# A change to a kernel

A Trainium2 kernel in Tile for eight cores. Each change is traced through the code before it is run; then its result is given, and at the end why.

## The reference

~~~python
import jax, jax.numpy as jnp
from jax import lax
import numpy as np
D_MODEL = 1024
BATCH = 1
SEQ = 1024
DEPTH = 2
CHUNK = 64
Q_BLOCK = 2 * CHUNK
N_MIXERS = 2
CONV_WIDTH = 3
MIX_WIDTH = D_MODEL
SB_HEADS = 16
SB_HEAD_DIM = MIX_WIDTH // SB_HEADS
N_MEM = 256
MEM_HEADS = 4
MEM_HEAD_DIM = 128
MEM_WIDTH = MEM_HEADS * MEM_HEAD_DIM
IN_WIDTH = 3 * MIX_WIDTH + MEM_WIDTH
OUT_WIDTH = MIX_WIDTH + MEM_WIDTH
D_FF = -(-(8 * D_MODEL) // (3 * 256)) * 256
N_CONV_LAYERS = (DEPTH + N_MIXERS - 1) // N_MIXERS
EPS = 1e-6
kernel_name = "hybrid_shortconv_stickbreaking_memxattn"
def rmsnorm(x, g):
    xf = x.astype(jnp.float32)
    y = xf * lax.rsqrt(jnp.mean(xf * xf, axis=-1, keepdims=True) + EPS)
    return (y * g.astype(jnp.float32)).astype(x.dtype)
def short_conv_mixer(b_gate, c_gate, u, w_conv):
    y = c_gate * u
    y = lax.conv_general_dilated(
        y, w_conv[:, None, :].astype(y.dtype),
        window_strides=(1,),
        padding=[(CONV_WIDTH - 1, 0)],
        dimension_numbers=("NWC", "WIO", "NWC"),
        feature_group_count=y.shape[-1])
    return b_gate * y
def stick_breaking_attention(q, k, v):
    b, h, s, dh = q.shape
    n_blk = s // Q_BLOCK
    scale = dh ** -0.5
    kf = k.astype(jnp.float32)
    vf = v.astype(jnp.float32)
    q_blocks = q.astype(jnp.float32).reshape(b, h, n_blk, Q_BLOCK, dh).transpose(2, 0, 1, 3, 4)
    key_pos = jnp.arange(s)
    def block(args):
        qb, t0 = args
        t = t0 + jnp.arange(Q_BLOCK)
        mask = key_pos[None, :] < t[:, None]
        z = jnp.einsum("bhqd,bhkd->bhqk", qb, kf) * scale
        log_keep = jnp.where(mask, jax.nn.log_sigmoid(-z), 0.0)
        later = lax.cumsum(log_keep, axis=3, reverse=True) - log_keep
        log_a = jax.nn.log_sigmoid(z) + later
        a = jnp.where(mask, jnp.exp(log_a), 0.0)
        return jnp.einsum("bhqk,bhkd->bhqd", a, vf)
    out = lax.map(block, (q_blocks, jnp.arange(n_blk) * Q_BLOCK))
    return out.transpose(1, 2, 0, 3, 4).reshape(b, h, s, dh).astype(q.dtype)
def memory_cross_attention(q, mem_kv, g_q, g_k):
    b, s, _ = q.shape
    m = mem_kv.shape[1]
    k, v = jnp.split(mem_kv, 2, axis=-1)
    qh = rmsnorm(q.reshape(b, s, MEM_HEADS, MEM_HEAD_DIM), g_q)
    kh = rmsnorm(k.reshape(b, m, MEM_HEADS, MEM_HEAD_DIM), g_k)
    vh = v.reshape(b, m, MEM_HEADS, MEM_HEAD_DIM)
    scores = jnp.einsum("bshd,bmhd->bhsm", qh, kh).astype(jnp.float32) * (MEM_HEAD_DIM ** -0.5)
    p = jax.nn.softmax(scores, axis=-1).astype(vh.dtype)
    o = jnp.einsum("bhsm,bmhd->bshd", p, vh)
    return o.reshape(b, s, MEM_WIDTH)
def setup_float32(seed: int = 0) -> dict:
    key = jax.random.key(0)
    ks = jax.random.split(key, 13)
    f32 = jnp.float32
    x = jax.random.normal(ks[0], (BATCH, SEQ, D_MODEL), f32)
    mem = jax.random.normal(ks[1], (BATCH, N_MEM, D_MODEL), f32)
    w_in = jax.random.normal(ks[2], (DEPTH, D_MODEL, IN_WIDTH), f32) * D_MODEL ** -0.5
    w_out = jax.random.normal(ks[3], (DEPTH, OUT_WIDTH, D_MODEL), f32) * OUT_WIDTH ** -0.5
    w_mem_kv = jax.random.normal(ks[4], (DEPTH, D_MODEL, 2 * MEM_WIDTH), f32) * D_MODEL ** -0.5
    w_conv = jax.random.normal(ks[5], (N_CONV_LAYERS, CONV_WIDTH, MIX_WIDTH), f32) * CONV_WIDTH ** -0.5
    w_ffn_in = jax.random.normal(ks[6], (DEPTH, D_MODEL, 2 * D_FF), f32) * D_MODEL ** -0.5
    w_ffn_out = jax.random.normal(ks[7], (DEPTH, D_FF, D_MODEL), f32) * D_FF ** -0.5
    g_mix = 1.0 + 0.02 * jax.random.normal(ks[8], (DEPTH, D_MODEL), f32)
    g_mem = 1.0 + 0.02 * jax.random.normal(ks[9], (DEPTH, D_MODEL), f32)
    g_ffn = 1.0 + 0.02 * jax.random.normal(ks[10], (DEPTH, D_MODEL), f32)
    g_q = 1.0 + 0.02 * jax.random.normal(ks[11], (DEPTH, MEM_HEAD_DIM), f32)
    g_k = 1.0 + 0.02 * jax.random.normal(ks[12], (DEPTH, MEM_HEAD_DIM), f32)
    return {"x": x, "mem": mem, "w_in": w_in, "w_out": w_out, "w_mem_kv": w_mem_kv,
            "w_conv": w_conv, "w_ffn_in": w_ffn_in, "w_ffn_out": w_ffn_out,
            "g_mix": g_mix, "g_mem": g_mem, "g_ffn": g_ffn, "g_q": g_q, "g_k": g_k}
def reference_float32(x, mem, w_in, w_out, w_mem_kv, w_conv, w_ffn_in, w_ffn_out,
              g_mix, g_mem, g_ffn, g_q, g_k):
    b, s, _ = x.shape
    for i in range(DEPTH):
        h = rmsnorm(x, g_mix[i])
        proj = h @ w_in[i]
        p0, p1, p2 = jnp.split(proj[..., :3 * MIX_WIDTH], 3, axis=-1)
        q_mem = proj[..., 3 * MIX_WIDTH:]
        if i % N_MIXERS == 0:
            mixed = short_conv_mixer(p0, p1, p2, w_conv[i // N_MIXERS])
        else:
            def heads(t):
                return t.reshape(b, s, SB_HEADS, SB_HEAD_DIM).transpose(0, 2, 1, 3)
            o = stick_breaking_attention(heads(p0), heads(p1), heads(p2))
            mixed = o.transpose(0, 2, 1, 3).reshape(b, s, MIX_WIDTH)
        mem_kv = rmsnorm(mem, g_mem[i]) @ w_mem_kv[i]
        mem_out = memory_cross_attention(q_mem, mem_kv, g_q[i], g_k[i])
        x = x + jnp.concatenate([mixed, mem_out], axis=-1) @ w_out[i]
        h = rmsnorm(x, g_ffn[i])
        gate, up = jnp.split(h @ w_ffn_in[i], 2, axis=-1)
        x = x + (jax.nn.silu(gate) * up) @ w_ffn_out[i]
    return x
_drawn_inputs = setup_float32
def setup_float32(seed=0):
    import zlib
    import numpy as np
    out = dict(_drawn_inputs(seed))
    spreads = {}
    factors = {'g_mem': 8.0, 'g_ffn': 3.366, 'g_q': 8.0, 'g_k': 8.0}
    for name, (base, spread) in spreads.items():
        noise = np.random.default_rng([zlib.crc32(name.encode()), seed]).standard_normal(out[name].shape)
        drawn = base * np.exp(spread * noise) if base else spread * noise
        out[name] = __import__('jax').numpy.asarray(drawn.astype(out[name].dtype))
    for name, factor in factors.items():
        out[name] = (out[name] * factor).astype(out[name].dtype)
    return out
def setup_inputs():
    return {k: jnp.asarray(v).astype(jnp.bfloat16) for k, v in setup_float32(0).items()}
def reference(**inputs):
    out = reference_float32(**{k: v.astype(jnp.float32) for k, v in inputs.items()})
    return jax.tree.map(lambda v: v.astype(jnp.bfloat16), out)
~~~

## The kernel

This version passes the check below. Parts that the changes do not touch are left out, as marked.

~~~python
from concourse import mybir
import concourse.bass as bass
BF = mybir.dt.bfloat16
F32 = mybir.dt.float32
I32 = mybir.dt.int32
AF = mybir.ActivationFunctionType
ALU = mybir.AluOpType
AX = mybir.AxisListType
ALL = ("core_a", "core_b", "hbm")
EPS = 1e-6
NEG = -1e30
def input_shard_spec():
# ... lines 13 to 17 left out
def kernel(tc, ins, outs):
    nc = tc.nc
    x, mem = ins["x"][0], ins["mem"][0]
    out = outs[0][0]
    pid = nc.partition_id()
    par = pid % 2
# ... lines 24 to 26 left out
    dv, ac, pe, gp, sp = nc.vector, nc.scalar, nc.tensor, nc.gpsimd, nc.sync
    with tc.sbuf_pool(name="wts", bufs=1) as wp, \
# ... lines 29 to 31 left out
        def acc(name="acc"):
            return pp.tile([128, 512], F32, name=name, tag="acc", bufs=5)
        def small(shape, dt, name="sm"):
            return pp.tile(shape, dt, name=name, tag="sm", bufs=3)
        xrt = ap.tile([128, 16, 512], BF, name="xrt")
        xr = [xrt[:, 8 * h:8 * h + 8, :] for h in range(2)]
        xv = xrt[:].rearrange("p a b -> p (a b)").rearrange("p (R k f) -> p R k f", R=8, k=8)
        x1 = [ap.tile([128, 8, 512], BF, name=f"x1{h}") for h in range(2)]
        hb = [[ap.tile([128, 8, 512], BF, name=f"hb{h}{t}") for t in range(3)] for h in range(2)]
        mx = [hb[h][0] for h in range(2)]
        mo = [hb[h][1][:].rearrange("p a b -> p (a b)").rearrange("p (t r f) -> p t r f", t=2, r=8) for h in range(2)]
        ssx = ap.tile([128, 8], F32, name="ssx")
        ssr = [[ap.tile([128, 8, 4], F32, name=f"ssr{h}{i}") for i in range(3)] for h in range(2)]
        def flat(t, lo, n):
            return t[:, lo:lo + n, :].rearrange("p a b -> p (a b)")
        identf = ap.tile([128, 128], F32, name="identf")
        ident = ap.tile([128, 128], BF, name="ident")
# ... lines 49 to 51 left out
        onesb = ap.tile([128, 1], BF, name="onesb")
        c128 = ap.tile([128, 1], F32, name="c128")
        for t in (ident, identf):
            dv.memset(t[:], 0.0)
            gp.affine_select(t[:], t[:], pattern=[[-1, 128]], compare_op=ALU.not_equal, fill=1.0, base=0, channel_multiplier=1)
        dv.memset(negm[:], 0.0)
# ... lines 58 to 71 stand in the diff
        nsem = [0]
        def bcast(dst, src, pattern, mode="repeat"):
            s = cc.sems[nsem[0]]
# ... lines 75 to 92 stand in the diff
            raw = wk.tile([128, 8, 256], BF, name="kvraw", tag="kvraw", bufs=1)
            if after is not None:
                gate(raw, after)
            for s in range(2):
                sp.dma_start(
# ... lines 98 to 119 stand in the diff
                gate(t, after)
            sp.dma_start(out=t[:], in_=ins["w_out"][l].rearrange("(k p) n -> p k n", p=128))
            return t
        def load_f1(l, after=None):
            t = wp.tile([128, 8, 768], BF, name="wf1", tag="wf1")
            if after is not None:
                gate(t, after)
            for s in range(2):
                sp.dma_start(out=t[:, :, s * 256:(s + 1) * 256],
                             in_=ins["w_ffn_in"][l][:, bass.ds(pid * 256 + s * 2816, 256)].rearrange("(k p) n -> p k n", p=128))
            for s in range(2):
                sp.dma_start(out=t[:, :, 512 + s * 128:640 + s * 128],
                             in_=ins["w_ffn_in"][l][:, bass.ds(ch2 * 128 + s * 2816, 128)].rearrange("(k p) n -> p k n", p=128))
            return t
        def load_f2(l, after=None):
            t = wp.tile([128, 22, 128], BF, name="wf2", tag="wf2")
            if after is not None:
# ... lines 137 to 169 stand in the diff
            ps = acc("warm")
            for _ in range(n):
                pe.matmul(ps[:], wz[:, 0:128], wz[:], start=True, stop=True)
        warm(7)
# ... lines 174 to 180 stand in the diff
                pe.transpose(tp[:, k, :], memn[:, t, k * 128:(k + 1) * 128], ident[:])
            dv.tensor_copy(memT[:, :, t * 128:(t + 1) * 128], tp[:])
        def fold_tiles():
            return [wk.tile([128, 8, 256], BF, name=n, tag=n, bufs=1) for n in ("kvhi", "kvlo")]
        def fold_lo(l, raw, hi, lo, k):
            dv.scalar_tensor_tensor(lo[:, k, :], in0=raw[:, k, :], scalar=gmemf[:, l, k:k + 1], in1=hi[:, k, :], op0=ALU.mult, op1=ALU.subtract)
        def mem_kv(l, fold):
            vh = ap.tile([128, 2, 128], BF, name=f"vh{l}")
            vl = ap.tile([128, 2, 128], BF, name=f"vl{l}") if l == 0 else None
            khT = ap.tile([128, 256], F32, name=f"khT{l}")
# ... lines 191 to 217 stand in the diff
                dv.tensor_scalar(kn[:], pss[t][:, 0:128], rk[:, t:t + 1], None, op0=ALU.mult)
                kns.append(kn)
            yield
            for t in range(2):
                tp = small([128, 128], F32, "tpk")
                pe.transpose(tp[:], kns[t][:], identf[:])
                dv.tensor_scalar(khT[:, t * 128:(t + 1) * 128], tp[:], gqk[:, l:l + 1], None, op0=ALU.mult)
            yield
        xo = [ap.tile([128, 512], F32, name=f"xo{h}") for h in range(2)]
        xog = [ap.tile([128, 512], F32, name=f"xog{h}") for h in range(2)]
        def split_cols(cols):
            hl = wk.tile([128, 2, 4], BF, name="hl", tag="hl", bufs=2)
            dv.tensor_copy(hl[:, 0, :], cols[:, 0:4])
            dv.tensor_tensor(hl[:, 1, :], cols[:, 0:4], hl[:, 0, :], op=ALU.subtract)
            return hl
        def spread_hl(hl, name):
            ps = small([128, 512], F32, "spr")
            for t in range(4):
                for i in range(2):
                    pe.matmul(ps[:, t * 128:(t + 1) * 128], hl[:, i, t:t + 1].to_broadcast([128, 128]), ident[:],
                              start=i == 0, stop=i == 1)
            b = wk.tile([128, 512], F32, name=name, tag="rb", bufs=3)
            ac.copy(b[:], ps[:])
# ... lines 241 to 259 stand in the diff
            return [xq[:, k, :] for k in range(8)]
        def qproj(ws, xq):
            q = acc("q")
            n = 0
            for w in ws:
                for k in range(8):
# ... lines 266 to 271 stand in the diff
            sq = wk.tile([128, 256], F32, name="sqq", tag="sqq", bufs=1)
# ... lines 273 to 279 stand in the diff
                pe.matmul(mp[:, t:t + 1], sq[:, t * 128:(t + 1) * 128], c128[:], start=True, stop=True)
            s = small([128, 2, 256], F32, "sc")
            for t in range(2):
# ... lines 283 to 290 stand in the diff
            dv.scalar_tensor_tensor(nb[:], in0=mxs[:], scalar=-1.0, in1=rq[:], op0=ALU.mult, op1=ALU.mult)
            p32 = wk.tile([128, 2, 256], F32, name="p32", tag="p32", bufs=1)
            sm = wk.tile([128, 2], F32, name="sm", tag="smx", bufs=2)
            for t in range(2):
                ac.activation(p32[:, t, :], s[:, t, :], AF.Exp, bias=nb[:, t:t + 1], scale=rq[:, t:t + 1], accum_out=sm[:, t:t + 1])
            yield
            rs = wk.tile([128, 2], F32, name="rs", tag="rs", bufs=2)
            dv.reciprocal(rs[:], sm[:])
            pb = wk.tile([128, 2, 256], BF, name="pb", tag="pb", bufs=1)
            for t in range(2):
                dv.tensor_scalar(pb[:, t, :], p32[:, t, :], rs[:, t:t + 1], None, op0=ALU.mult)
            yield
            tp = small([128, 2, 256], BF, "tpp")
            for t in range(2):
                for j in range(2):
                    pe.transpose(tp[:, j, t * 128:(t + 1) * 128], pb[:, t, j * 128:(j + 1) * 128], ident[:])
            pT = wk.tile([128, 2, 256], BF, name="pT", tag="pT", bufs=1)
# ... lines 308 to 329 stand in the diff
                pe.matmul(ps[:], w[:, k, s * 128:(s + 1) * 128], rhs(h, k), start=k == 0, stop=k == 7)
            return ps
        def from_x0(h, k):
            return xv[:, 4 * h:4 * h + 4, k, :]
        def from_xr(h, k):
            return xr[h][:, k, :]
        def from_x1(h, k):
            return x1[h][:, k, :]
        def outproj(l, h, cell):
            ps = cell["ps"] = acc()
# ... lines 340 to 347 left out
        def residual(h, cell, gi, gnext, dst, i):
            ps = cell["ps"]
            snd = wk.tile([128, 512], BF, name="snd", tag="snd", bufs=2)
            dv.scalar_tensor_tensor(snd[:], in0=ps[:], scalar=gf[:, gi:gi + 1], in1=xog[h][:], op0=ALU.mult, op1=ALU.add)
            bcast(dst[h][:], snd[:], "R p f -> S p R f")
            dv.tensor_tensor(xo[h][:], ps[:], xo[h][:], op=ALU.add)
            sq = wk.tile([128, 512], BF, name="sq", tag="sq", bufs=2)
            ac.activation(sq[:], xo[h][:], AF.Square)
            if gnext is not None:
                ac.activation(xog[h][:], xo[h][:], AF.Copy, scale=gf[:, gnext:gnext + 1])
            yield
            mp = small([128, 4], F32, "ssp")
            for t in range(4):
                pe.matmul(mp[:, t:t + 1], sq[:, t * 128:(t + 1) * 128], onesb[:], start=True, stop=True)
            s4 = wk.tile([128, 4], F32, name="s4", tag="s4", bufs=2)
            dv.tensor_copy(s4[:], mp[:])
            bcast(ssr[h][i][:], s4[:], "R p f -> S p R f")
            yield
        rbs = {}
        def ffn_in(l, h, i):
            cols = [(0, 2), (1, 3), (4, 5)]
            for t in range(3):
# ... lines 370 to 375 left out
                g1 = wk.tile([128, 512], F32, name="g1", tag="g1", bufs=2)
# ... lines 377 to 379 left out
                u1 = wk.tile([128, 512], F32, name="u1", tag="u1", bufs=2)
                dv.tensor_tensor(u1[:], u[:], rb[:], op=ALU.mult)
                hh = wk.tile([128, 512], BF, name="hh", tag="hh", bufs=3)
# ... lines 383 to 385 left out
        def ffn_out(l, h, cell, c0=0, c1=512):
            ps = cell["ps"] = acc()
            parts = [(2 * r + t, t, r) for t in range(2) for r in range(8)] + [(16 + r, 2, r) for r in range(6)]
            for n, (c, t, r) in enumerate(parts):
                if n in (8, 16):
                    yield
                pe.matmul(ps[:, 0:c1 - c0], wf2[l][:, c, :], hb[h][t][:, r, c0:c1], start=n == 0, stop=n == 21)
            yield
        def run(g, n=None):
            i = 0
            for _ in g:
                i += 1
                if i == n:
# ... lines 399 to 430 stand in the diff
            pe.transpose(tp[:, k, :], xown[:, k * 128:(k + 1) * 128], ident[:])
        dv.tensor_copy(xs[:, 0:4, :], tp[:, 0:4, :])
# ... lines 433 to 545 stand in the diff
        load_q(1, wq1[:])
        next(g_kv1)
        fa = ffn_in(0, 0, 0)
        next(fa)
        next(rbb)
        run(fa)
        wout.append(load_out(1, after=xo[1][:, 0:1]))
        fb = ffn_in(0, 1, 0)
# ... lines 554 to 560 stand in the diff
        run(fb)
        ob = ffn_out(0, 1, cb)
        qp = wk.tile([128, 2, 512], BF, name="qp", tag="kvhi", bufs=1)
        kTt = wk.tile([128, 2, 512], BF, name="kT", tag="kvlo", bufs=1)
        vvt = wk.tile([128, 2, 8, 128], BF, name="vv", tag="kvraw", bufs=1)
        gp.memset(vvt[:], 0.0)
# ... lines 567 to 569 left out
        def in1(h):
# ... lines 571 to 573 left out
            qs = proj(h, win1, 0, from_xr)
            m, r = recv_stats(h, 1)
            rb = spread(r, f"rb_1{h}")
# ... lines 577 to 595 left out
        def attn(h):
# ... lines 597 to 602 left out
                extra = wk.tile([128, 4, 512], BF, name="extra", tag="extra", bufs=1)
# ... lines 604 to 639 left out
            for n, (a, j) in enumerate(units):
# ... lines 641 to 653 left out
                if n % 2:
                    yield
            for n in (2 * nj - 2, 2 * nj - 1):
                av(n)
            mt = wk.tile([128, 512], BF, name="mt", tag="mt", bufs=2)
            dv.tensor_copy(mt[:], o[:])
            bcast(mx[h][:], mt[:], "R p f -> S p R f")
        next(ob)
        ia = in1(0)
# ... lines 663 to 669 stand in the diff
        run(at0, 2)
        next(ia)
        next(rbb)
        run(at0, 2)
        next(ma)
        next(ma)
# ... lines 676 to 681 left out
        mb, q = next(ib)
        wf1.append(load_f1(1, after=q[0][:, 0:1]))
        at1 = attn(1)
        run(at1, 2)
        next(ib)
        run(at1, 2)
        ca, cb = {}, {}
        oa = outproj(1, 0, ca)
# ... lines 690 to 696 stand in the diff
        run(at1, 2)
        next(mb)
        next(ra)
        run(at1)
# ... lines 701 to 707 stand in the diff
        run(fa)
        fb = ffn_in(1, 1, 2)
        run(fb, 4)
        tp = small([128, 4, 128], F32, "tpxo")
        for t in range(4):
            pe.transpose(tp[:, t, :], xo[1][:, t * 128:(t + 1) * 128], identf[:])
        xot = wk.tile([128, 4, 128], F32, name="xot", tag="rb", bufs=3)
        dv.tensor_copy(xot[:], tp[:])
        def send_out(h, t0, ft, nt):
            fin = flat(xr[h], 2 * t0, 2 * nt)
            bcast(fin.rearrange("p (t r f) -> p t r f", t=nt, r=8), ft[:], "R p t f -> S p t R f")
            r0 = h * 512 + t0 * 128
            sp.dma_start(out=out[r0:r0 + nt * 128, :].rearrange("(t p) f -> p t f", p=128),
                         in_=fin.rearrange("p (t f) -> p t f", t=nt))
        def final_tok(t0, nt):
            ps = [acc() for _ in range(nt)]
# ... lines 724 to 739 left out
        dv.tensor_tensor(xf[:], ca["ps"][:], xo[0][:], op=ALU.add)
        next(fb)
        tp = small([128, 4, 128], BF, "tpf")
# ... lines 743 to 755 left out
~~~

## The check

Each version is built for the chip and then run in the instruction-level simulator with its race detector on. The run must end, and the outputs must be finite and agree with the reference within bounds. A version can fail by a data race, a semaphore race, a deadlock, NaN or inf, wrong values, a read of memory that it has not written, or a refusal by the build. The simulator fills memory that was never written with NaN and refuses most reads of bytes that still belong to an earlier tile. Tile gives a tile its slot at its first write; tiles of one tag take their slots in the order in which the code first writes them, while other ready work may be reordered; a deadlock over slots is found when the kernel is built.

## Change 1, to the kernel above

~~~diff
--- before.py
+++ after.py
@@ -58,14 +58,23 @@
         gp.affine_select(negm[:], negm[:], pattern=[[1, 128]], compare_op=ALU.is_gt, fill=NEG, base=0, channel_multiplier=-1)
         dv.memset(nones[:], -1.0)
         gp.affine_select(ntri[:], nones[:], pattern=[[-1, 128]], compare_op=ALU.is_ge, fill=0.0, base=0, channel_multiplier=1)
-        dv.memset(onesb[:], 1.0)
+        dv.memset(onesb[:], 1.0 / 1024)
+        nhalf = ap.tile([128, 8], F32, name="nhalf")
+        dv.memset(nhalf[:], -0.5)
         dv.memset(c128[:], 1.0 / 128)
-        memx = wk.tile([128, 4, 512], BF, name="memx", tag="extra", bufs=1)
-        memn = flat(memx, 0, 4).rearrange("p (t d) -> p t d", t=2)
-        ac.dma_start(out=memn, in_=mem.rearrange("(t p) d -> p t d", p=128))
+        xown = flat(x1[0], 6, 2)
+        sp.dma_start(out=xown, in_=x[bass.ds(pid * 128, 128), :])
+        grow = ap.tile([34, 128], BF, name="grow")
+        ac.dma_start(out=grow[0:16, :], in_=ins["g_mem"].rearrange("l (k p) -> (l k) p", p=128))
+        ac.dma_start(out=grow[16:24, :], in_=ins["g_mix"][0].rearrange("(k p) -> k p", p=128))
+        ac.dma_start(out=grow[24:26, :], in_=ins["g_ffn"][:, bass.ds(pid * 128, 128)])
+        ac.dma_start(out=grow[26:27, :], in_=ins["g_mix"][1:2, bass.ds(pid * 128, 128)])
+        ac.dma_start(out=grow[27:29, :], in_=ins["g_q"][:, :])
+        ac.dma_start(out=grow[29:31, :], in_=ins["g_k"][:, :])
+        ac.dma_start(out=grow[31:34, :], in_=ins["w_conv"][0])
         shared = [xrt[:]] + [t[:] for t in x1 + hb[0] + hb[1] + ssr[0] + ssr[1] + [ssx]]
         NS = 40
-        msched = tc.manual_schedule(engines={mybir.EngineType.PE, mybir.EngineType.Activation, mybir.EngineType.DVE, mybir.EngineType.SP})
+        msched = tc.manual_schedule(engines={mybir.EngineType.PE, mybir.EngineType.Activation, mybir.EngineType.DVE, mybir.EngineType.SP, mybir.EngineType.Pool})
         msched.__enter__()
         cctx = tc.collective(replica_groups=[list(range(8))], shared_outs=shared, sems=NS)
         cc = cctx.__enter__()
@@ -75,18 +84,6 @@
             nsem[0] += 1
             inc = cc.remote_dma_broadcast_einops(dst, src, remote_sem=s, **{mode: pattern})
             cc.wait_inc(s, inc, acquire=[dst])
-        gmix0 = ap.tile([128, 8], BF, name="gmix0")
-        gmemb = ap.tile([128, 2, 8], BF, name="gmemb")
-        gown = ap.tile([128, 8], BF, name="gown")
-        wcv = ap.tile([128, 3], BF, name="wcv")
-        with nc.allow_non_contiguous_dma(reason="small per-feature vectors"):
-            ac.dma_start(out=gmemb[:], in_=ins["g_mem"].rearrange("l (k p) -> p l k", p=128))
-            ac.dma_start(out=gmix0[:], in_=ins["g_mix"][0].rearrange("(k p) -> p k", p=128))
-            for i, src in enumerate((ins["g_ffn"][0, bass.ds(pid * 128, 128)], ins["g_mix"][1, bass.ds(pid * 128, 128)],
-                                     ins["g_ffn"][1, bass.ds(pid * 128, 128)], ins["g_q"][0], ins["g_k"][0],
-                                     ins["g_q"][1], ins["g_k"][1])):
-                gp.dma_start(out=gown[:, i:i + 1], in_=src.unsqueeze(1))
-            gp.dma_start(out=wcv[:], in_=ins["w_conv"][0].rearrange("t c -> c t"))
         def gate(t, src):
             dv.tensor_copy(t[:, 0, 0:1], src)
         def load_kv(l, after=None):
@@ -98,22 +95,18 @@
                     out=raw[:, :, s * 128:(s + 1) * 128],
                     in_=ins["w_mem_kv"][l][:, bass.ds(head * 128 + s * 512, 128)].rearrange("(k p) n -> p k n", p=128))
             return raw
-        xown = flat(x1[0], 6, 2)
-        sp.dma_start(out=xown, in_=x[bass.ds(pid * 128, 128), :])
-        kvraw0 = load_kv(0)
         def load_q(l, t):
             sp.dma_start(out=t, in_=ins["w_in"][l][:, bass.ds(head * 128 + 3072, 128)].rearrange("(k p) n -> p k n", p=128))
-        wq0r = flat(x1[1], 0, 2).rearrange("p (k n) -> p k n", k=8)
-        load_q(0, wq0r)
+        def load_in_part(l, t, s):
+            sp.dma_start(out=t[:, :, s * 128:(s + 1) * 128],
+                         in_=ins["w_in"][l][:, bass.ds(pid * 128 + s * 1024, 128)].rearrange("(k p) n -> p k n", p=128))
         def load_in(l, after=None):
             t = wp.tile([128, 8, 384], BF, name=f"win{l}")
             if after is not None:
                 gate(t, after)
             for s in range(3):
-                sp.dma_start(out=t[:, :, s * 128:(s + 1) * 128],
-                             in_=ins["w_in"][l][:, bass.ds(pid * 128 + s * 1024, 128)].rearrange("(k p) n -> p k n", p=128))
+                load_in_part(l, t, s)
             return t
-        win0 = load_in(0)
         def load_out(l, after=None):
             t = wp.tile([128, 12, 128], BF, name=f"wout{l}")
             if after is not None:
@@ -137,33 +130,16 @@
                 gate(t, after)
             sp.dma_start(out=t[:], in_=ins["w_ffn_out"][l].rearrange("(k p) n -> p k n", p=128))
             return t
-        wout = [load_out(0)]
-        kvraw1 = load_kv(1)
-        wf1 = [load_f1(0)]
-        wf2 = [load_f2(0)]
-        def rsqrt_ops(t, n, name, steps=3):
-            y = wk.tile([128, 8], F32, name="nw_y", tag="nw_y", bufs=4)
-            a = wk.tile([128, 8], F32, name="nw_a", tag="nw_a", bufs=4)
-            i = wk.tile([128, 8], I32, name="nw_i", tag="nw_i", bufs=4)
+        def rsqrt(t, n, name):
             r = ap.tile([128, n], F32, name=name)
-            ops = [lambda: dv.tensor_scalar(i[:, :n], t.bitcast(I32), 1, None, op0=ALU.logical_shift_right),
-                   lambda: dv.tensor_scalar(y[:, :n].bitcast(I32), i[:, :n], -1.0, float(0x5F3759DF), op0=ALU.mult, op1=ALU.add)]
-            for s in range(steps):
-                dst = r[:, :] if s == steps - 1 else y[:, :n]
-                ops += [lambda: dv.scalar_tensor_tensor(a[:, :n], in0=y[:, :n], scalar=-0.5, in1=y[:, :n], op0=ALU.mult, op1=ALU.mult),
-                        lambda: dv.tensor_tensor(a[:, :n], a[:, :n], t, op=ALU.mult),
-                        lambda dst=dst: dv.scalar_tensor_tensor(dst, in0=a[:, :n], scalar=1.5, in1=y[:, :n], op0=ALU.add, op1=ALU.mult)]
-            return r, ops
+            gp.tensor_tensor(r[:], t, nhalf[:, :n], op=ALU.pow)
+            return r
         def weave(*lists):
             lists = [list(x) for x in lists]
             while any(lists):
                 for x in lists:
                     if x:
                         x.pop(0)()
-        def rsqrt(t, n, name, steps=3):
-            r, ops = rsqrt_ops(t, n, name, steps)
-            weave(ops)
-            return r
         wz = wk.tile([128, 512], BF, name="wz", tag="mt", bufs=2)
         dv.memset(wz[:], 0.0)
         def warm(n):
@@ -174,7 +150,6 @@
         memT = ap.tile([128, 8, 256], BF, name="memT")
         mmean = ap.tile([128, 2], F32, name="mmean")
         kvs = {}
-        fills = {}
         def mem_T(t):
             tp = small([128, 8, 128], BF, "tpm")
             for k in range(8):
@@ -191,27 +166,28 @@
             ks = ap.tile([128, 2], F32, name=f"ks{l}")
             kvs[l] = (khT, vh, vl)
             pss = []
-            mm = [small([128, 256], F32, "kvps") for t in range(2)]
+            mm = [acc("kvps")[:, 0:256] if l else small([128, 256], F32, "kvps")[:] for t in range(2)]
             for i, w in enumerate(fold):
-                for t in range(2):
-                    for k in range(8):
-                        pe.matmul(mm[t][:], memT[:, k, t * 128:(t + 1) * 128], w[:, k, :], start=i == 0 and k == 0, stop=i == 1 and k == 7)
+                for k in range(8):
+                    for t in range(2):
+                        pe.matmul(mm[t], memT[:, k, t * 128:(t + 1) * 128], w[:, k, :], start=i == 0 and k == 0, stop=i == 1 and k == 7)
+                if i == 0:
+                    yield
             yield
             for t in range(2):
                 ps = mm[t]
                 kv = wk.tile([128, 256], F32, name="kvf", tag="kvf", bufs=2)
-                ac.copy(kv[:], ps[:])
+                ac.copy(kv[:], ps)
                 junk = wk.tile([128, 128], F32, name="junk2", tag="junk2", bufs=2)
-                ac.activation(junk[:], kv[:, 0:128], AF.Square, accum_out=ks[:, t:t + 1])
+                ac.activation(junk[:], kv[:, 0:128], AF.Square, scale=128 ** -0.5, accum_out=ks[:, t:t + 1])
                 dv.tensor_scalar(vh[:, t, :], kv[:, 128:256], mrstd[:, t:t + 1], None, op0=ALU.mult)
                 if l == 0:
                     dv.scalar_tensor_tensor(vl[:, t, :], in0=kv[:, 128:256], scalar=mrstd[:, t:t + 1], in1=vh[:, t, :],
                                             op0=ALU.mult, op1=ALU.subtract)
                 pss.append(kv)
             yield
-            dv.scalar_tensor_tensor(ks[:], in0=ks[:], scalar=1.0 / 128, in1=meps[:], op0=ALU.mult, op1=ALU.add)
-            rk, ops = rsqrt_ops(ks[:], 2, f"rk{l}")
-            weave(ops, *fills.pop(("kv", l), []))
+            gp.tensor_tensor(ks[:], ks[:], meps[:], op=ALU.add)
+            rk = rsqrt(ks[:], 2, f"rk{l}")
             kns = []
             for t in range(2):
                 kn = wk.tile([128, 128], F32, name="kn", tag="kn", bufs=2)
@@ -241,19 +217,16 @@
             return b
         def spread(cols, name):
             return spread_hl(split_cols(cols), name)
-        def stats(ss, name):
-            n = 8 if name == "x" else 4
-            m = ap.tile([128, n], F32, name="m_" + name)
-            dv.tensor_scalar(m[:], ss, 1.0 / 1024, EPS, op0=ALU.mult, op1=ALU.add)
-            return m, rsqrt(m[:], n, "r_" + name, steps=2)
         def recv_stats(h, i):
             ss = wk.tile([128, 4], F32, name="ss4", tag="ss4", bufs=2)
             dv.tensor_reduce(ss[:], ssr[h][i][:].rearrange("p r t -> p t r"), axis=AX.X, op=ALU.add)
-            return stats(ss[:], f"{i}{h}")
+            m = ap.tile([128, 4], F32, name=f"m_{i}{h}")
+            gp.tensor_scalar(m[:], ss[:], EPS, None, op0=ALU.add)
+            return m, rsqrt(m[:], 4, f"r_{i}{h}")
         def xq_copy(l, h):
             if l == 0:
-                xq = wk.tile([128, 2, 8, 128], BF, name="xq", tag="xq", bufs=1)
-                dv.tensor_copy(xq[:], xv[:, bass.ds(par * 2 + 4 * h, 2), :, :])
+                xq = flat(hb[h][2], 0, 4).rearrange("p (t k f) -> p t k f", t=2, k=8)
+                gp.tensor_copy(xq, xv[:, bass.ds(par * 2 + 4 * h, 2), :, :])
                 return [xq[:, :, k, :] for k in range(8)]
             xq = wk.tile([128, 8, 256], BF, name="xq", tag="xq", bufs=1)
             dv.tensor_copy(xq[:], xr[h][:, :, bass.ds(par * 256, 256)])
@@ -266,6 +239,11 @@
                     pe.matmul(q[:, 0:256], w[:, k, :], xq[k], start=n == 0, stop=n == 8 * len(ws) - 1)
                     n += 1
             return q
+        def q_evac0(q, qf, sq, h):
+            c = slice(256 * h, 256 * h + 256)
+            ac.copy(qf[:, c], q[:, 0:256])
+            ac.activation(sq[:, c], q[:, 0:256], AF.Square)
+            return qf[:, c], sq[:, c]
         def q_evac(q):
             qf = wk.tile([128, 256], F32, name="qf", tag="qf", bufs=1)
             ac.copy(qf[:], q[:, 0:256])
@@ -273,7 +251,7 @@
             ac.activation(sq[:], q[:, 0:256], AF.Square)
             return qf, sq
         def memattn(l, h, qq, m):
-            khT, vh, vl = kvs[l]
+            khT, vh, _ = kvs[l]
             qf, sq = qq
             mp = small([128, 2], F32, "mp")
             for t in range(2):
@@ -283,8 +261,7 @@
                 pe.matmul(s[:, t, :], qf[:, t * 128:(t + 1) * 128], khT[:], start=True, stop=True)
             tt = wk.tile([128, 2], F32, name="tt", tag="tt", bufs=2)
             dv.scalar_tensor_tensor(tt[:], in0=m[:, bass.ds(par * 2, 2)], scalar=EPS, in1=mp[:], op0=ALU.mult, op1=ALU.add)
-            rq, ops = rsqrt_ops(tt[:], 2, f"rq{l}{h}")
-            weave(ops, *fills.pop(("q", l, h), []))
+            rq = rsqrt(tt[:], 2, f"rq{l}{h}")
             mxs = wk.tile([128, 2], F32, name="mxs", tag="mxs", bufs=2)
             dv.reduce_max(mxs[:], s[:], axis=AX.X)
             nb = wk.tile([128, 2], F32, name="nb", tag="nb", bufs=2)
@@ -308,22 +285,68 @@
             dv.tensor_copy(pT[:], tp[:])
             yield
             o = small([128, 256], F32, "o")
-            vs = [vh, vl] if vl is not None else [vh]
-            n = 0
-            for v in vs:
-                for j in range(2):
-                    pe.matmul(o[:], v[:, j, :], pT[:, j, :], start=n == 0, stop=n == 2 * len(vs) - 1)
-                    n += 1
-            if l == 0:
+            for j in range(2):
+                pe.matmul(o[:], vh[:, j, :], pT[:, j, :], start=j == 0, stop=j == 1)
+            ms = wk.tile([128, 256], BF, name="ms1", tag="ms", bufs=2)
+            ac.copy(ms[:], o[:])
+            bcast(mo[h][:, 0], ms[:], "R p f -> S p R f")
+            yield
+        def memattn0(q, m):
+            khT, vh, vl = kvs[0]
+            mp = small([128, 4], F32, "mp")
+            s = []
+            for h in range(2):
+                qf, sq = q[h]
+                for t in range(2):
+                    pe.matmul(mp[:, 2 * h + t:2 * h + t + 1], sq[:, t * 128:(t + 1) * 128], c128[:], start=True, stop=True)
+            tt = wk.tile([128, 4], F32, name="tt0", tag="tt0", bufs=1)
+            mxs = wk.tile([128, 4], F32, name="mxs0", tag="mxs0", bufs=1)
+            nb = wk.tile([128, 4], F32, name="nb0", tag="nb0", bufs=1)
+            sm = wk.tile([128, 4], F32, name="sm0", tag="sm0", bufs=1)
+            rs = wk.tile([128, 4], F32, name="rs0", tag="rs0", bufs=1)
+            for h in range(2):
+                dv.scalar_tensor_tensor(tt[:, 2 * h:2 * h + 2], in0=m[:, bass.ds(par * 2 + 4 * h, 2)], scalar=EPS,
+                                        in1=mp[:, 2 * h:2 * h + 2], op0=ALU.mult, op1=ALU.add)
+            rq = rsqrt(tt[:], 4, "rq0")
+            for h in range(2):
+                sc = small([128, 2, 256], F32, "sc")
+                s.append(sc)
+                for t in range(2):
+                    pe.matmul(sc[:, t, :], q[h][0][:, t * 128:(t + 1) * 128], khT[:], start=True, stop=True)
+                dv.reduce_max(mxs[:, 2 * h:2 * h + 2], sc[:], axis=AX.X)
+            yield
+            dv.scalar_tensor_tensor(nb[:], in0=mxs[:], scalar=-1.0, in1=rq[:], op0=ALU.mult, op1=ALU.mult)
+            p32 = [wk.tile([128, 2, 256], F32, name="p320", tag="g1", bufs=2) for h in range(2)]
+            for h in range(2):
+                for t in range(2):
+                    c = slice(2 * h + t, 2 * h + t + 1)
+                    ac.activation(p32[h][:, t, :], s[h][:, t, :], AF.Exp, bias=nb[:, c], scale=rq[:, c], accum_out=sm[:, c])
+            yield
+            pb = [wk.tile([128, 2, 256], BF, name="pb0", tag="hh", bufs=3) for h in range(2)]
+            for h in range(2):
+                dv.reciprocal(rs[:, 2 * h:2 * h + 2], sm[:, 2 * h:2 * h + 2])
+                for t in range(2):
+                    dv.tensor_scalar(pb[h][:, t, :], p32[h][:, t, :], rs[:, 2 * h + t:2 * h + t + 1], None, op0=ALU.mult)
+            yield
+            for h in range(2):
+                tp = small([128, 2, 256], BF, "tpp")
+                for t in range(2):
+                    for j in range(2):
+                        pe.transpose(tp[:, j, t * 128:(t + 1) * 128], pb[h][:, t, j * 128:(j + 1) * 128], ident[:])
+                pT = wk.tile([128, 2, 256], BF, name="pT0", tag="snd", bufs=2)
+                dv.tensor_copy(pT[:], tp[:])
+                yield
+                o = small([128, 256], F32, "o")
+                n = 0
+                for v in (vh, vl):
+                    for j in range(2):
+                        pe.matmul(o[:], v[:, j, :], pT[:, j, :], start=n == 0, stop=n == 3)
+                        n += 1
                 ms = wk.tile([128, 2, 256], BF, name="ms0", tag="ms", bufs=2)
                 ac.copy(ms[:, 0, :], o[:])
                 dv.tensor_tensor(ms[:, 1, :], o[:], ms[:, 0, :], op=ALU.subtract)
                 bcast(mo[h], ms[:], "R p t f -> S p t R f")
-            else:
-                ms = wk.tile([128, 256], BF, name="ms1", tag="ms", bufs=2)
-                ac.copy(ms[:], o[:])
-                bcast(mo[h][:, 0], ms[:], "R p f -> S p R f")
-            yield
+                yield
         def proj(h, w, s, rhs):
             ps = acc()
             for k in range(8):
@@ -399,32 +422,9 @@
                     return
         halo = ap.tile([128, 2, 2], F32, name="halo")
         dv.memset(halo[:, 0, :], 0.0)
-        raws = []
-        def conv_a(h, rb, p0, p1):
-            rb2, b, t1 = [flat(x1[h], 2 * i, 2).bitcast(F32) for i in range(3)]
-            ops = [lambda: dv.tensor_tensor(rb2, rb[:], rb[:], op=ALU.mult),
-                   lambda: dv.tensor_tensor(b, p0[:], rb[:], op=ALU.mult),
-                   lambda: dv.tensor_tensor(t1, p1[:], rb2, op=ALU.mult)]
-            return (b, t1, rb2), ops
-        def conv_b(h, bt, p2):
-            b, t1, _ = bt
-            y = wk.tile([128, 514], F32, name="y", tag="y", bufs=1)
-            dv.tensor_copy(y[:, 0:2], halo[:, h, :])
-            dv.tensor_tensor(y[:, 2:514], p2[:], t1, op=ALU.mult)
-            if h == 0:
-                dv.tensor_copy(halo[:, 1, :], y[:, 512:514])
-            c = flat(x1[h], 6, 2).bitcast(F32)
-            ac.activation(c, y[:, 2:514], AF.Copy, scale=wcf[:, 2:3])
-            mt = wk.tile([128, 512], BF, name="mt", tag="mt", bufs=2)
-            def finish():
-                dv.tensor_tensor(mt[:], c, b, op=ALU.mult)
-                bcast(mx[h][:], mt[:], "R p f -> S p R f")
-            def keep():
-                dv.tensor_copy(xo[h][:].rearrange("p (t f) -> p t f", t=4).unsqueeze(2), xv[:, 4 * h:4 * h + 4, bass.ds(pid, 1), :])
-                ac.activation(xog[h][:], xo[h][:], AF.Copy, scale=gf[:, 0:1])
-            return [lambda: dv.scalar_tensor_tensor(c, in0=y[:, 1:513], scalar=wcf[:, 1:2], in1=c, op0=ALU.mult, op1=ALU.add),
-                    lambda: dv.scalar_tensor_tensor(c, in0=y[:, 0:512], scalar=wcf[:, 0:1], in1=c, op0=ALU.mult, op1=ALU.add),
-                    finish, keep]
+        win0 = wp.tile([128, 8, 384], BF, name="win0")
+        for i in range(2):
+            load_in_part(0, win0, i)
         xs = flat(x1[0], 4, 2).rearrange("p (k f) -> p k f", k=8)
         tp = small([128, 8, 128], BF, "tpx")
         for k in range(8):
@@ -433,113 +433,164 @@
         ac.copy(xs[:, 4:8, :], tp[:, 4:8, :])
         for i in range(2):
             bcast(xv[:, :, 4 * i:4 * i + 4, :], xs[:, 4 * i:4 * i + 4, :], "R p k f -> S p R k f")
+        gate(win0[:, :, 256:384], xs[:, 4, 0:1])
+        load_in_part(0, win0, 2)
         sx = wk.tile([128, 1], F32, name="sx", tag="s4", bufs=2)
-        ac.activation(flat(x1[1], 2, 2), xown, AF.Square, accum_out=sx[:])
+        ac.activation(flat(x1[1], 2, 2), xown, AF.Square, scale=1.0 / 32, accum_out=sx[:])
         bcast(ssx[:].unsqueeze(2), sx[:], "R p f -> S p R f")
-        gmemf = ap.tile([128, 2, 8], F32, name="gmemf")
-        dv.tensor_copy(gmemf[:], gmemb[:])
-        gmixf = ap.tile([128, 8], F32, name="gmixf")
-        dv.tensor_copy(gmixf[:], gmix0[:])
+        memx = wk.tile([128, 4, 512], BF, name="memx", tag="extra", bufs=1)
+        memn = flat(memx, 0, 4).rearrange("p (t d) -> p t d", t=2)
+        sp.dma_start(out=memn, in_=mem.rearrange("(t p) d -> p t d", p=128))
+        kvraw0 = load_kv(0)
+        wq0r = flat(hb[0][2], 4, 2).rearrange("p (k n) -> p k n", k=8)
+        load_q(0, wq0r)
+        wout = [load_out(0)]
+        kvraw1 = load_kv(1)
+        wf1 = [load_f1(0)]
+        wf2 = [load_f2(0)]
+        tp = small([128, 34], BF, "tpg")
+        pe.transpose(tp[:], grow[:], ident[0:34, 0:34])
+        gall = ap.tile([128, 34], F32, name="gall")
+        dv.tensor_copy(gall[:], tp[:])
+        gmemf = gall[:, 0:16].rearrange("p (l k) -> p l k", l=2)
+        gmixf, gf, wcf = gall[:, 16:24], gall[:, 24:27], gall[:, 31:34]
+        warm(10)
+        for k in range(8):
+            dv.tensor_scalar(win0[:, k, 0:256], win0[:, k, 0:256], gmixf[:, k:k + 1], None, op0=ALU.mult)
+        for k in range(8):
+            ac.activation(win0[:, k, 256:384], win0[:, k, 256:384], AF.Copy, scale=gmixf[:, k:k + 1])
+        gqk = ap.tile([128, 2], F32, name="gqk")
+        dv.scalar_tensor_tensor(gqk[:], in0=gall[:, 27:29], scalar=128 ** -0.5, in1=gall[:, 29:31], op0=ALU.mult, op1=ALU.mult)
+        P = {}
+        def pj(h, s, i):
+            if i == 0:
+                P[h, s] = acc()
+            for k in range(4 * i, 4 * i + 4):
+                pe.matmul(P[h, s][:], win0[:, k, s * 128:(s + 1) * 128], from_x0(h, k), start=k == 0, stop=k == 7)
+        for h, i in ((0, 0), (0, 1), (1, 0), (1, 1), (0, 2)):
+            pj(h, i, 0)
+        pj(0, 0, 1)
+        pj(0, 1, 1)
+        pj(0, 2, 1)
+        mall = ap.tile([128, 8], F32, name="m_x")
+        gp.tensor_scalar(mall[:], ssx[:], EPS, None, op0=ALU.add)
+        rall = rsqrt(mall[:], 8, "r_x")
+        xq = [xq_copy(0, h) for h in range(2)]
+        hl = [split_cols(rall[:, 4 * h:4 * h + 4]) for h in range(2)]
+        def spread0(h):
+            ps = small([128, 512], F32, "spr")
+            for t in range(4):
+                for i in range(2):
+                    pe.matmul(ps[:, t * 128:(t + 1) * 128], hl[h][:, i, t:t + 1].to_broadcast([128, 128]), ident[:],
+                              start=i == 0, stop=i == 1)
+            rb2, rb = [flat(x1[h], 2 * i, 2).bitcast(F32) for i in range(2)]
+            ac.copy(rb, ps[:])
+            ac.activation(rb2, ps[:], AF.Square)
+            return rb, rb2
+        conv = {}
+        def conv_a(h, r):
+            rb, rb2 = r
+            b = flat(x1[h], 4, 2).bitcast(F32)
+            t1 = rb2
+            dv.tensor_tensor(t1, P[h, 1][:], rb2, op=ALU.mult)
+            y = wk.tile([128, 514], F32, name="y", tag="y", bufs=1)
+            dv.tensor_copy(y[:, 0:2], halo[:, h, :])
+            dv.tensor_tensor(y[:, 2:514], P[h, 2][:], t1, op=ALU.mult)
+            if h == 0:
+                dv.tensor_copy(halo[:, 1, :], y[:, 512:514])
+            dv.tensor_tensor(b, P[h, 0][:], rb, op=ALU.mult)
+            c = flat(x1[h], 6, 2).bitcast(F32)
+            ac.activation(c, y[:, 2:514], AF.Copy, scale=wcf[:, 2:3])
+            conv[h] = (y, b, c)
+        def conv_b(h):
+            y, b, c = conv[h]
+            dv.scalar_tensor_tensor(c, in0=y[:, 1:513], scalar=wcf[:, 1:2], in1=c, op0=ALU.mult, op1=ALU.add)
+            dv.scalar_tensor_tensor(c, in0=y[:, 0:512], scalar=wcf[:, 0:1], in1=c, op0=ALU.mult, op1=ALU.add)
+            mt = wk.tile([128, 512], BF, name="mt", tag="mt", bufs=2)
+            dv.tensor_tensor(mt[:], c, b, op=ALU.mult)
+            bcast(mx[h][:], mt[:], "R p f -> S p R f")
+        def keep(h):
+            dv.tensor_copy(xo[h][:].rearrange("p (t f) -> p t f", t=4).unsqueeze(2), xv[:, 4 * h:4 * h + 4, bass.ds(pid, 1), :])
+            ac.activation(xog[h][:], xo[h][:], AF.Copy, scale=gf[:, 0:1])
+        r0 = spread0(0)
+        pj(1, 0, 1)
+        pj(1, 1, 1)
         mem_T(0)
         mem_T(1)
-        warm(4)
         hi0, lo0 = fold_tiles()
+        conv_a(0, r0)
+        pj(1, 2, 0)
+        pj(1, 2, 1)
+        r1 = spread0(1)
         for k in range(0, 8, 2):
             ac.activation(hi0[:, k, :], kvraw0[:, k, :], AF.Copy, scale=gmemf[:, 0, k:k + 1])
         for k in range(1, 8, 2):
             dv.tensor_scalar(hi0[:, k, :], kvraw0[:, k, :], gmemf[:, 0, k:k + 1], None, op0=ALU.mult)
+        for k in (1, 3, 5, 7):
+            fold_lo(0, kvraw0, hi0, lo0, k)
+        conv_b(0)
+        for k in (0, 2, 4, 6):
+            fold_lo(0, kvraw0, hi0, lo0, k)
         for t in range(2):
             junk = flat(x1[1], 4 + 2 * t, 2)
-            ac.activation(junk, memn[:, t, :], AF.Square, accum_out=mmean[:, t:t + 1])
+            ac.activation(junk, memn[:, t, :], AF.Square, scale=1.0 / 32, accum_out=mmean[:, t:t + 1])
+        gp.tensor_scalar(mmean[:], mmean[:], EPS, None, op0=ALU.add)
+        mrstd = rsqrt(mmean[:], 2, "mrstd")
+        meps = ap.tile([128, 2], F32, name="meps")
+        gp.tensor_scalar(meps[:], mmean[:], EPS, None, op0=ALU.mult)
         g_kv0 = mem_kv(0, (hi0, lo0))
-        meps = ap.tile([128, 2], F32, name="meps")
-        mrstd, mops = rsqrt_ops(mmean[:], 2, "mrstd")
-        for k in (1, 3, 5, 7):
-            fold_lo(0, kvraw0, hi0, lo0, k)
-        weave([lambda: dv.tensor_scalar(mmean[:], mmean[:], 1.0 / 1024, EPS, op0=ALU.mult, op1=ALU.add)] + mops,
-              [lambda k=k: fold_lo(0, kvraw0, hi0, lo0, k) for k in (0, 2, 4, 6)])
-        dv.tensor_scalar(meps[:], mmean[:], EPS, None, op0=ALU.mult)
+        next(g_kv0)
         next(g_kv0)
         wq0 = [wp.tile([128, 8, 128], BF, name=f"wq0{i}") for i in range(2)]
         for k in range(8):
             g = gmixf[:, k:k + 1]
             ac.activation(wq0[0][:, k, :], wq0r[:, k, :], AF.Copy, scale=g)
             dv.scalar_tensor_tensor(wq0[1][:, k, :], in0=wq0r[:, k, :], scalar=g, in1=wq0[0][:, k, :], op0=ALU.mult, op1=ALU.subtract)
-        xqa = xq_copy(0, 0)
-        q = qproj(wq0, xqa)
-        for k in range(8):
-            g = gmixf[:, k:k + 1]
-            dv.tensor_scalar(win0[:, k, 0:256], win0[:, k, 0:256], g, None, op0=ALU.mult)
-            gp.tensor_scalar(win0[:, k, 256:384], win0[:, k, 256:384], g, None, op0=ALU.mult)
-        gf = ap.tile([128, 8], F32, name="gf")
-        dv.tensor_copy(gf[:, 0:7], gown[:, 0:7])
-        wcf = ap.tile([128, 3], F32, name="wcf")
-        dv.tensor_copy(wcf[:], wcv[:])
-        gqk = ap.tile([128, 2], F32, name="gqk")
-        for l in range(2):
-            dv.scalar_tensor_tensor(gqk[:, l:l + 1], in0=gf[:, 3 + 2 * l:4 + 2 * l], scalar=128 ** -0.5,
-                                    in1=gf[:, 4 + 2 * l:5 + 2 * l], op0=ALU.mult, op1=ALU.mult)
         next(g_kv0)
-        q = q_evac(q)
-        p0 = proj(0, win0, 0, from_x0)
-        p1 = proj(0, win0, 1, from_x0)
-        mall = ap.tile([128, 8], F32, name="m_x")
-        rall, rops = rsqrt_ops(mall[:], 8, "r_x", steps=2)
-        mop = lambda: dv.tensor_scalar(mall[:], ssx[:], 1.0 / 1024, EPS, op0=ALU.mult, op1=ALU.add)
-        fills["kv", 0] = [[mop] + rops]
+        qf = wk.tile([128, 512], F32, name="qf0", tag="u1", bufs=2)
+        sq = wk.tile([128, 512], F32, name="sq0", tag="u1", bufs=2)
+        qs = []
+        q0 = qproj(wq0, xq[0])
+        qs.append(q_evac0(q0, qf, sq, 0))
+        q1 = qproj(wq0, xq[1])
+        conv_a(1, r1)
         next(g_kv0)
-        hl0 = split_cols(rall[:, 0:4])
-        hl1 = split_cols(rall[:, 4:8])
         next(g_kv0)
-        rb0 = spread_hl(hl0, "rb_x0")
-        ma = memattn(0, 0, q, mall[:, 0:4])
-        bt0, ops = conv_a(0, rb0, p0, p1)
-        xqs = []
-        fills["q", 0, 0] = [[lambda: xqs.append(xq_copy(0, 1))] + ops]
+        qs.append(q_evac0(q1, qf, sq, 1))
         hi1, lo1 = fold_tiles()
+        ma = memattn0(qs, mall)
+        next(ma)
+        conv_b(1)
         for k in range(8):
             ac.activation(hi1[:, k, :], kvraw1[:, k, :], AF.Copy, scale=gmemf[:, 1, k:k + 1])
-        next(ma)
-        p2 = proj(0, win0, 2, from_x0)
-        rest = conv_b(0, bt0, p2)
-        q = qproj(wq0, xqs[0])
-        next(ma)
-        weave(rest)
-        q = q_evac(q)
-        p0 = proj(1, win0, 0, from_x0)
-        next(ma)
-        for k in range(0, 4):
-            fold_lo(1, kvraw1, hi1, lo1, k)
-        rb1 = spread_hl(hl1, "rb_x1")
-        next(ma)
-        mb = memattn(0, 1, q, mall[:, 4:8])
-        bt1, ops = conv_a(1, rb1, p0, None)
-        fills["q", 0, 1] = [ops[:2] + [lambda k=k: fold_lo(1, kvraw1, hi1, lo1, k) for k in range(4, 8)]]
-        next(mb)
-        p1 = proj(1, win0, 1, from_x0)
-        next(mb)
-        dv.tensor_tensor(bt1[1], p1[:], bt1[2], op=ALU.mult)
-        p2 = proj(1, win0, 2, from_x0)
-        weave(conv_b(1, bt1, p2))
         ca, cb = {}, {}
         oa, ob = outproj(0, 0, ca), outproj(0, 1, cb)
         next(oa)
-        next(mb)
-        next(mb)
+        next(ma)
+        for h in range(2):
+            keep(h)
+        next(ma)
+        g_kv1 = mem_kv(1, (hi1, lo1))
+        next(g_kv1)
+        next(ma)
+        for k in range(8):
+            fold_lo(1, kvraw1, hi1, lo1, k)
+        next(ma)
+        next(ma)
+        next(ma)
+        next(ob)
+        next(g_kv1)
         msched.__exit__(None, None, None)
         msched = tc.manual_schedule(engines={mybir.EngineType.PE, mybir.EngineType.SP})
         msched.__enter__()
         next(oa)
-        ra = residual(0, ca, 0, 1, x1, 0)
+        ra = residual(0, ca, 0, 2, x1, 0)
         next(ra)
-        g_kv1 = mem_kv(1, (hi1, lo1))
-        next(g_kv1)
         next(g_kv1)
         next(g_kv1)
         next(ra)
         next(ob)
-        next(ob)
-        rbb = residual(1, cb, 0, 1, x1, 0)
+        rbb = residual(1, cb, 0, 2, x1, 0)
         next(rbb)
         win1 = load_in(1, after=xo[1][:, 0:1])
         wq1 = wp.tile([128, 8, 128], BF, name="wq1")
@@ -554,7 +605,7 @@
         run(fb, 3)
         ca, cb = {}, {}
         run(ffn_out(0, 0, ca))
-        ra = residual(0, ca, 1, 2, xr, 1)
+        ra = residual(0, ca, 2, 1, xr, 1)
         next(ra)
         next(fb)
         next(ra)
@@ -663,7 +714,7 @@
         run(ia, 3)
         next(ob)
         next(ob)
-        rbb = residual(1, cb, 1, 2, xr, 1)
+        rbb = residual(1, cb, 2, 1, xr, 1)
         next(rbb)
         ma, _ = next(ia)
         at0 = attn(0)
@@ -690,7 +741,7 @@
         next(oa)
         run(at1, 2)
         next(oa)
-        ra = residual(0, ca, 2, None, x1, 2)
+        ra = residual(0, ca, 1, None, x1, 2)
         next(ra)
         wf2.append(load_f2(1, after=xo[0][:, 0:1]))
         next(mb)
@@ -701,7 +752,7 @@
         fa = ffn_in(1, 0, 2)
         run(fa, 3)
         run(outproj(1, 1, cb))
-        rbb = residual(1, cb, 2, None, x1, 2)
+        rbb = residual(1, cb, 1, None, x1, 2)
         next(rbb)
         next(fa)
         next(rbb)
~~~

### Trace

1. The hunks in order.
 - Constants: `onesb` becomes 1/1024, `nhalf` is new, `xown` loads before the collective context, `grow` [34,128] replaces the column loads, Pool joins `manual_schedule`.
 - Loads: the `gmix0`/`gmemb`/`gown`/`wcv` columns go; `load_in_part` appears; the SP loads move later.
 - `rsqrt` becomes one Pool `pow`; `rsqrt_ops`, `fills` and `stats` go.
 - `mem_kv`: one more yield, `acc` banks for l=1, scaled squares, Pool arithmetic.
 - The EPS add and `rsqrt` of `recv_stats`, and `xq_copy(0)`, move to Pool, `xq` into `hb[h][2]`; `q_evac0` and `memattn0` are new.
 - Layer-0 front: `pj`, `spread0`, new `conv_a`/`conv_b`, `keep`, a new order.
 - The `gi`/`gnext` numbers of `residual` change.

2. Gains. Rows of `grow`: 0–15 `g_mem`, 16–23 `g_mix[0]`, 24–25 `g_ffn[0..1]`, 26 `g_mix[1]`, 27–28 `g_q`, 29–30 `g_k`, 31–33 `w_conv`. That covers all 34 rows before `pe.transpose(tp[:], grow[:], ident[0:34, 0:34])`. The output is [128,34] bf16, the input's dtype, with an even count, so every 2-byte pair fills an aligned word. `gf = gall[:, 24:27]` holds ffn0, ffn1, mix1. Layer 0 uses (0,2), its FFN (2,1), layer 1 (1,None): ffn0→mix1, mix1→ffn1, ffn1. All six residual calls agree. `gqk` multiplies columns 27:29 by 29:31, one column per layer.

3. Are the means still means? `onesb` gives sum/1024 in `ssp`, and 1/1024 is exact in bf16. `recv_stats` then adds only EPS. `sx` and `mmean` use Square with scale 1/32, so squares carry 1/1024. `ks` uses scale 128**-0.5 and adds `meps` = EPS·(mean+EPS), the same value as before. `pow` with -0.5 on positive arguments gives the reciprocal root. Any other use of `onesb` would be in lines left out.

4. Are the Pool operands legal? In the new code Pool touches `ss`, `m`, `ks`, `meps`, `tt`, `ssx`, `mall`, `mmean`, `nhalf`, `xv`, the `xq` rows of `hb[h][2]` and the `rsqrt` results, all in SBUF. The Trainium skill's PSUM page forbids PSUM to this engine; none of these is PSUM. Widths are 2, 4 or 8, within `nhalf[:, :n]`. The Trainium skill does not say whether `pow` is accepted; no printed line refuses it.

5. Generator counts. `mem_kv` now yields five times. `g_kv0`: two after its creation, one after `wq0`, two after `conv_a(1)`; five. `g_kv1`: one before the fourth `next(ma)`, one after `next(ob)`, two after the first `next(ra)`, one after `load_q(1, ...)`; five. `memattn0` yields 3+2·2=7; calls are 1 before `conv_b(1)`, 1 after `next(oa)`, 1 after `keep`, 1 after `next(g_kv1)`, 3 at the end; seven, so both `mo` broadcasts go out. `ob` keeps two calls, one moved into the first schedule.

6. `acc`, five banks. Both warm tiles have no reader. `pj` opens P00, P01, P10, P11, P02: five live. P12 is first written after `conv_a(0)`, which reads P01, P02 and P00. Its PE order: `spread0(0)` precedes, so the DVE work PE waits for needs nothing later on PE. Then P10, P11, P12, q0, q1 make five exactly. `conv_a(1)` and `q_evac0` free them before `ca`; then `ca`, two `kvps`, `cb` make four. Closed.

7. `sm`, three banks. tpx, tpg, spr, tpm, tpm, spr are each evacuated where they are made. Two `kvps` live until the third `next(g_kv0)`, with no other small tile between. `mp` plus two `sc` make three; `mp` is read by `tt` before the first `sc`. Then `sc` is drained by Exp before `tpp`. The one-bank-per-tile split keeps the interleaved t=0,1 accumulation of `mem_kv` in separate banks, so one `start` cannot clear the other's bits.

8. SBUF tags. `qf0`/`sq0` fill both `u1` slots at 2 KiB each; `p320` two `g1`; `pb0` two of three `hh`; `pT0` two `snd`; sizes match the later owners. `y`, one buffer: `conv_b(0)` reads precede the first write of `conv_a(1)`. `mt`, two buffers: `wz` is last read in `warm(10)`, long before the second convolution tile.

9. Does `kvraw`, one buffer, deadlock? SP issues `kvraw1` and must wait for the last `fold_lo(0, ...)`. Behind it SP holds `wf1` and `wf2`, which the folds do not need. Those folds follow `conv_a(0)` on DVE, which needs `win0`, x and `ssx`; their loads and broadcasts stand before `kvraw1` in the code. If a broadcast were issued on SP, `mx[0]` would wait behind `kvraw1`, but no fold waits on it. No cycle appears.

10. `lo1` and `hi1`: the first `next(g_kv1)` uses `hi1` only and stops at the new yield; the second, using `lo1`, comes after all eight `fold_lo(1, ...)`. In Pool order each operation needs only producers earlier in the code.

11. Overlap inside `x1`. `rb2` rows 0–1, `rb` 2–3, `b` 4–5, `c` 6–7. For h=0, `b` covers `xs` and `c` covers `xown`; both are local reads on a tile that is tracked, broadcast source included. `t1 = rb2` is in place and is read only after its write. For h=1 the `memn` squares go to rows 4–7 before `conv_a(1)` rewrites them.

12. Could a peer overwrite `hb[0][2]` while `xq` (rows 0–3) or `wq0r` (rows 4–5) is read? A peer writes that buffer only in its FFN, after it has `x1[0]` and statistics from every core. This core sends those after its `outproj`, which needs `mo[0]`, which comes from `pb`, Exp, `sc`, `qf` and the q matmuls. Both reads lie before that chain's end. For `hb[1][2]` the chain through `mo[1]` is the same. `x1[h]` is guarded by `mx[h]`, sent after `b` and `c` are last read. `xr[h]` is overwritten after the first FFN, while `keep(h)` feeds the `snd` that the FFN needs.

13. `gate(win0[:, :, 256:384], xs[:, 4, 0:1])` writes column 256 of k=0, then the DMA covers it; the scaling follows. `win0` 0:256 has its two loads earlier. `xown` is written into `x1[0]` before the collective context opens; no remote write to `x1` precedes the first residual, so the bytes stay. What entering the context does to a shared tile already written is not printed.

14. Convolution arithmetic: `y = p2·p1·rb²`, taps 2, 1, 0 against y[2:514], y[1:513], y[0:512], times p0·rb; the halo takes y[512:514]. This agrees with the reference.

15. Weighing. No certain fault was found. The riskiest new access is `xq`/`wq0r` inside the remotely written `hb[0][2]`, closed by `bcast(mo[h], ms[:], ...)` depending on the q products. What remains open is `pow` on Pool and the early `xown` write. The forecast is a pass.

Verdict before the run: it passes the check (chance of passing: 80 in 100).

### Result

The version passed the check.

## Why change 1 passed

A near version produced NaN or inf:

~~~text
concourse.bass_interp.WorkerFailure: Worker process crashed during simulation: 1 (exit code 1), 2 (exit code 1), 3 (exit code 1), 4 (exit code 1), 5 (exit code 1), 6 (exit code 1), 7 (exit code 1), 8 (exit code 1)
Worker 1 raised bass_rust.NonfiniteError: unnamed has 80 nonfinite elements, 0.244140625%
(The other workers' errors are in this exception's `raised`, and on stderr.)
~~~

From that version to this one:

~~~diff
--- before.py
+++ after.py
@@ -443,5 +443,5 @@
         sp.dma_start(out=memn, in_=mem.rearrange("(t p) d -> p t d", p=128))
         kvraw0 = load_kv(0)
-        wq0r = flat(x1[1], 0, 2).rearrange("p (k n) -> p k n", k=8)
+        wq0r = flat(hb[0][2], 4, 2).rearrange("p (k n) -> p k n", k=8)
         load_q(0, wq0r)
         wout = [load_out(0)]
~~~

The place that could most easily have broken is the raw query weight `wq0r`. It is loaded early, and it is read only after two `next(g_kv0)`, when `wq0[0]` and `wq0[1]` are folded from it.

`r1 = spread0(1)` now comes before that fold. It writes `rb2` as fp32 over rows 0–1 of `x1[1]`. The version that passed keeps `wq0r` in `flat(hb[0][2], 4, 2)`. There rows 0–3 hold `xq`, and the peers' writes come only in the FFN, after this core's q products.

The near version kept `flat(x1[1], 0, 2)`: the same 2 KiB per partition as `rb2`. Tile keeps the written order, so nothing races. The fold then takes the fp32 words of `rb2` as bf16 pairs. A low mantissa half read as bf16 has an arbitrary exponent, so huge values, inf or NaN can follow.

The message fits: 80 elements at 0.244140625% means 32768 in all, the size of a [128, 256] operand. The part of `q` that is used, its copy in `qf` and its square in `sq` all have that size; the message names no instruction, so it does not say which.

In the kernel before the change the same placement was safe. `conv_a(1, ...)` wrote `rb2` through `fills["q", 0, 1]`, after `wq0` was folded.

The rule, from the code: conflicting accesses through aliased views of one tile keep program order under Tile, and a later write destroys what a still later read expects.

On a chip. No chip run of this version is shown, and a pass in the simulator leaves that open.

The trace in hindsight. The forecast was right. Step 12 decided it, placing `xq` in rows 0–3 and `wq0r` in rows 4–5 and closing the peer writes. Step 11 set out that `rb2` takes rows 0–1 of `x1`, but never asked why `wq0r` had to leave those rows, which is the near version's fault. The result settles, for the simulator, the doubts of step 4 (`pow` on Pool) and step 13 (`xown` written before the collective context). Step 3 rested on left-out lines for other uses of `onesb`, and step 9 on a supposition about which queue issues a broadcast.

To carry over. When a reordering moves the first write of a scratch view earlier, list every other view of those bytes and check that each one's last read still stands before that write in the code.
